# A change to a kernel

A Trainium2 kernel in Tile. Each change is traced through the code before it is run; then its result is given, and at the end why.

## The inputs

From the reference program:

~~~python
D_MODEL = 1024
BATCH = 1
SEQ = 256
DEPTH = 1
CHUNK = 64
Q_BLOCK = 2 * CHUNK
HEAD_DIM = 64
CONV_CH = 256
CONV_W = 3
SB_HEADS = 6
FOX_HEADS = 6
SB_DIM = SB_HEADS * HEAD_DIM
FOX_DIM = FOX_HEADS * HEAD_DIM
D_MIX = CONV_CH + SB_DIM + FOX_DIM
D_IN = 3 * CONV_CH + 3 * SB_DIM + 3 * FOX_DIM + FOX_HEADS
N_MOD = 6
N_EXPERTS = 32
TOP_K = 4
D_EXPERT = D_MODEL
SWIGLU_ALPHA = 1.702
SWIGLU_LIMIT = 7.0
EPS = 1e-6
kernel_name = 'hybrid_conv_stickbreak_fox_moe_adaln'
_drawn_inputs = setup_inputs
def setup_inputs(seed: int = 0) -> dict:
    key = jax.random.key(seed)
    ks = jax.random.split(key, 24)
    nrm = jax.random.normal
    f32 = jnp.float32
    L, D, E = DEPTH, D_MODEL, N_EXPERTS
    return {
        'x': nrm(ks[0], (BATCH, SEQ, D), f32),
        'c': nrm(ks[1], (BATCH, D), f32),
        'norm1_g': 1.0 + 0.05 * nrm(ks[2], (L, D), f32),
        'w_ada': 0.5 * D ** -0.5 * nrm(ks[3], (L, D, N_MOD * D), f32),
        'b_ada': 0.02 * nrm(ks[4], (L, N_MOD * D), f32),
        'w_in': D ** -0.5 * nrm(ks[5], (L, D, D_IN), f32),
        'conv_w': CONV_W ** -0.5 * nrm(ks[6], (L, CONV_W, CONV_CH), f32),
        'sb_q_g': 1.0 + 0.05 * nrm(ks[7], (L, HEAD_DIM), f32),
        'sb_k_g': 1.0 + 0.05 * nrm(ks[8], (L, HEAD_DIM), f32),
        'fox_q_g': 1.0 + 0.05 * nrm(ks[9], (L, HEAD_DIM), f32),
        'fox_k_g': 1.0 + 0.05 * nrm(ks[10], (L, HEAD_DIM), f32),
        'fox_f_b': 2.0 + 0.5 * nrm(ks[11], (L, FOX_HEADS), f32),
        'out_norm_g': 1.0 + 0.05 * nrm(ks[12], (L, D_MIX), f32),
        'w_out': D_MIX ** -0.5 * nrm(ks[13], (L, D_MIX, D), f32),
        'norm2_g': 1.0 + 0.05 * nrm(ks[14], (L, D), f32),
        'router_w': D ** -0.5 * nrm(ks[15], (L, D, E), f32),
        'router_b': 0.01 * nrm(ks[16], (L, E), f32),
        'w_mlp1': D ** -0.5 * nrm(ks[17], (L, E, D, 2 * D_EXPERT), f32),
        'b_mlp1': 0.01 * nrm(ks[18], (L, E, 2 * D_EXPERT), f32),
        'w_mlp2': D_EXPERT ** -0.5 * nrm(ks[19], (L, E, D_EXPERT, D), f32),
        'b_mlp2': 0.01 * nrm(ks[20], (L, E, D), f32),
    }
def setup_inputs(seed=0):
    import zlib
    import numpy as np
    out = dict(_drawn_inputs(seed))
    spreads = {}
    factors = {'sb_q_g': 5.896,
     'sb_k_g': 6.644,
     'fox_q_g': 6.262,
     'fox_k_g': 5.046,
     'router_b': 3.484,
     'b_mlp1': 28.214,
     'b_mlp2': 34.867}
    for name, (base, spread) in spreads.items():
        noise = np.random.default_rng([zlib.crc32(name.encode()), seed]).standard_normal(out[name].shape)
        drawn = base * np.exp(spread * noise) if base else spread * noise
        out[name] = __import__('jax').numpy.asarray(drawn.astype(out[name].dtype))
    for name, factor in factors.items():
        out[name] = (out[name] * factor).astype(out[name].dtype)
    return out
~~~

## The kernel

This version passes the check below. Parts that the changes do not touch are left out, as marked.

~~~python
# ... lines 1 to 5 stand in the diff
from concourse.masks import make_identity
from concourse._compat import with_exitstack
F32 = mybir.dt.float32
F32R = mybir.dt.float32r
BF16 = mybir.dt.bfloat16
I32 = mybir.dt.int32
U32 = mybir.dt.uint32
AF = mybir.ActivationFunctionType
ALU = mybir.AluOpType
AX = mybir.AxisListType
PSUM = bass.MemoryType.PSUM
P = 128
D = 1024
KD = D // P
S = 256
NT = S // P
NE = 32
TOPK = 4
HD = 64
EPS = 1e-6
BIG = -1.0e30
CH = 2048
KINDS = {"l": 7, "h": 8, "x": 2, "c": 3}
RING = "llllccchhhhhhxhhlllx"
CAP = 64
MORE = ((64, 32), (96, 64), (160, 64), (224, 32))
# ... lines 32 to 38 stand in the diff
def trunk(ctx: ExitStack, tc: tile.TileContext, x_d, p1_d, p2_d, be_d, ada_d, win_d, wout_d, w1_d, w2_d, out_d):
    nc = tc.nc
    const = ctx.enter_context(tc.tile_pool(name="const", bufs=1))
    ring = ctx.enter_context(tc.tile_pool(name="ring", bufs=2))
    tmp = ctx.enter_context(tc.tile_pool(name="tmp", bufs=2))
    sm = ctx.enter_context(tc.tile_pool(name="sm", bufs=2))
    psA = ctx.enter_context(tc.tile_pool(name="psA", bufs=2, space=PSUM))
    psB = ctx.enter_context(tc.tile_pool(name="psB", bufs=2, space=PSUM))
    def big(kind, name):
        return ring.tile([P, CH], F32, tag=kind, bufs=KINDS[kind], name=name)
    def t2k(name, dtype=F32):
        return tmp.tile([P, 512], dtype, tag="t2", name=name)
    def t4o(name):
        return tmp.tile([P, 1024], F32, tag="o", bufs=1, name=name)
    def t1k(name, tag="aT"):
        return sm.tile([P, 256], F32, tag=tag, name=name)
    def pa(name):
        return psA.tile([P, 2, 512], F32, tag="A", name=name)
    def pj(name):
        return psB.tile([P, 512], F32, tag="J", name=name)
    def pb(name):
        return psB.tile([P, 512], F32, tag="B", name=name)
    last = []
    def mm(out, lhsT, rhs, start, stop):
        last[:] = [nc.tensor.matmul(out, lhsT, rhs, start=start, stop=stop, skip_group_check=True).ins]
    def turn(out, in_):
        last[:] = [nc.tensor.transpose(out, in_, ident).ins]
    def queue(*stages):
        for stage in stages:
            with tc.issue_after(last[0]) if last else nullcontext():
                stage()
    def mm3(out, lhsT, rhs, start, stop):
        for i, j in ((0, 0), (0, 1), (1, 0)):
            mm(out, lhsT[i].bitcast(F32R), rhs[j].bitcast(F32R), start and i + j == 0, stop and i == 1)
    def load(src, name, p=P, kind="l"):
        t = big(kind, name)[0:p, 0:src.shape[1]]
        nc.sync.dma_start(t, src)
        return t
    def split(t, name):
        hi, lo = big("h", f"{name}h"), big("h", f"{name}l")
        for i in range(2):
            cs = slice(i * CH // 2, (i + 1) * CH // 2)
            nc.scalar.copy(hi[:, cs].bitcast(F32R), t[:, cs])
            nc.vector.tensor_tensor(lo[:, cs].bitcast(F32R), t[:, cs], hi[:, cs], op=ALU.subtract)
        return hi, lo
    def view(pair, pattern, **kw):
        return tuple(t.rearrange(pattern, **kw) for t in pair)
    nc.scalar.preload_act_table_set("natural_log_exp_and_others")
    p1 = sm.tile([P, NP1], F32, tag="ox", name="p1")
# ... lines 88 to 100 stand in the diff
    nones, LT, NGE, zero, BD = (masks[:, i, :] for i in range(5))
    ONGT = masks[:, 5:7, :]
    NSB = masks[:, 7:10, :]
    NFX = masks[:, 10:13, :]
# ... lines 105 to 111 left out
    LE = sm.tile([P, P], F32, tag="ox", name="LE")
    keep(LE, ones, 0.0, -1, ALU.is_ge)
# ... lines 114 to 117 left out
    for t, sign, op in ((NSB, -1, ALU.is_gt), (NFX, 1, ALU.is_ge)):
        nc.vector.memset(t[:, 1, :], 0.0)
        for b in (0, 2):
            keep(t[:, b, :], zero, BIG, sign, op)
# ... lines 122 to 131 stand in the diff
        nc.vector.tensor_copy(SELE[r, :], ident[r, r])
    SEL6 = SELE[:, 0:6]
    slots = const.tile([P, CAP + 32], F32, name="slots")
    iote = const.tile([P, NE], F32, name="iote")
    for t, base in ((slots, 1), (iote, 0)):
        n = t.shape[1]
        ints = t2k(f"iota{base}", I32)[:, 0:n]
        nc.gpsimd.iota(ints, pattern=[[1, n]], base=base, channel_multiplier=0)
        nc.vector.tensor_copy(t, ints)
    epsc = const.tile([P, 1], F32, name="epsc")
    nc.vector.memset(epsc, EPS)
    def rsqrt_mean(out, in_, n):
        nc.scalar.activation(out, in_, AF.Ln, scale=1.0 / n, bias=epsc)
        nc.scalar.activation(out, out, AF.Exp, scale=-0.5)
    hT2 = tuple(big("c", f"hT{i}").rearrange("p (k s) -> p k s", k=KD) for i in "hl")
    xn = big("x", "xn").rearrange("p (t d) -> p t d", t=NT)
# ... lines 148 to 190 stand in the diff
        ss = sm.tile([P, 1], F32, tag="ss", name=f"n1ss{t}")
# ... lines 192 to 199 stand in the diff
        for i in range(2):
            for t in range(NT):
# ... lines 202 to 215 stand in the diff
            nc.vector.tensor_scalar(hT[:, k, :], tr, s1[:, k:k + 1], t1[:, k:k + 1], op0=ALU.mult, op1=ALU.add)
            nc.scalar.copy(hT2[0][:, k, :].bitcast(F32R), hT[:, k, :])
            nc.vector.tensor_tensor(hT2[1][:, k, :].bitcast(F32R), hT[:, k, :], hT2[0][:, k, :], op=ALU.subtract)
    gains = const.tile([P, 4], F32, name="gains")
    nc.vector.tensor_copy(gains, p1[:, C_G:C_G + 4])
    for j in (0, 2):
        nc.vector.tensor_scalar(gains[:, j:j + 1], p1[:, C_G + j:C_G + j + 1], HD ** -0.5, None, op0=ALU.mult)
    class Proj:
        def __init__(self, c, ps=None):
            self.c, self.ps = c, pj(f"pr{c}") if ps is None else ps
            self.w = view(split(win[c], f"win{c}"), "p (k n) -> p k n", k=KD)
            self.k = 0
        def steps(self, n=KD):
# ... lines 229 to 237 left out
    def v_cols(ps, c):
        at = (c - 6) * S
        nc.scalar.copy(v[:, :, at:at + S], ps.rearrange("p (t n) -> p t n", t=NT))
    def qk_norm(ps, i):
        sq = t2k(f"qksq{i}")
# ... lines 243 to 246 left out
        mixer, pair = i // 3, i % 3
# ... lines 248 to 255 left out
        ps = pa(f"sb{pair}")
# ... lines 257 to 266 left out
        nc.scalar.activation(e, e, AF.Exp, scale=-1.0)
        nc.scalar.activation(e, e, AF.Ln, bias=1.0)
# ... lines 269 to 273 left out
    def sb_weights(ps, e, r):
# ... lines 275 to 277 left out
        for j in range(2):
            nc.vector.tensor_tensor(e[:, j, :], ps[:, j, 0:384], NSB.rearrange("p b s -> p (b s)"), op=ALU.add)
        nc.scalar.activation(e, e, AF.Exp)
        return e
    def values(w, chunk):
        ps = pb(f"pv{chunk}")
        head = 2 * (chunk - 2)
        for t in range(NT):
            for j in range(2):
                o = ps[64 * j:64 * j + 64, 0:256] if t == 0 else ps[64 * j:64 * j + 64, P:S]
                rhs = w[:, j, 0:256] if t == 0 else w[:, j, 256:384]
                mm(o, v[:, t, (head + j) * HD:(head + j + 1) * HD], rhs, t == 0, t == 1)
        sq = next(scratch)
        nc.scalar.copy(sq[:, 512:512 + S], ps[:, 0:S])
        nc.scalar.activation(sq[:, 0:S], sq[:, 512:512 + S], AF.Square)
        return sq
    def head_norm(sq, chunk):
        ps = pb(f"hnps{chunk}")
        mm(ps[:, 0:S], BD, sq[:, 0:S], True, True)
        rsqrt_mean(sq[:, 256:256 + S], ps[:, 0:S], HD)
        nc.vector.scalar_tensor_tensor(yT[:, chunk, :], sq[:, 512:512 + S], p1[:, C_ON + chunk:C_ON + chunk + 1],
                                       sq[:, 256:256 + S], op0=ALU.mult, op1=ALU.mult)
    logf = const.tile([P, NT, 6], F32, name="logf")
    def forget_gate():
        ps = pb("flog")
        for h in range(2):
            for j in range(4):
                k = 2 * j + h
                mm(ps[32 * j:32 * j + 32, :S], fw[:, 32 * k:32 * k + 32], hT[:, k, :], h == 0, h == 1)
        part = sm.tile([P, 256], F32, tag="part", name="flogp")
        nc.scalar.copy(part, ps[:, :S])
        ps = pb("flogt")
        for t in range(NT):
            mm(ps[:, 8 * t:8 * t + 6], part[:, t * P:(t + 1) * P], SEL6, True, True)
        f = sm.tile([P, NT, 6], F32, tag="f", name="f")
        g = sm.tile([P, NT, 6], F32, tag="f", name="g")
        nc.vector.tensor_tensor(f, ps[:, 0:16].rearrange("p (t n) -> p t n", t=NT)[:, :, 0:6],
                                p1[:, C_FB:C_FB + 6].rearrange("p (o n) -> p o n", o=1).to_broadcast([P, NT, 6]),
                                op=ALU.add)
        nc.scalar.activation(g, f, AF.Abs)
        nc.scalar.activation(g, g, AF.Exp, scale=-1.0)
        nc.scalar.activation(g, g, AF.Ln, bias=1.0)
        nc.vector.scalar_tensor_tensor(logf, f, 0.0, g, op0=ALU.min, op1=ALU.subtract)
    def fox_scores(pair):
        q, k = qk[1][:, 2 * pair, :], qk[1][:, 2 * pair + 1, :]
        tt = big("h", f"fxt{pair}")
        fa = tt[:, 0:512].rearrange("p (j t s) -> p j t s", j=2, t=2)
# ... lines 325 to 331 stand in the diff
                r = slice(64 * j, 64 * j + 64)
                if blk == 0:
                    mm(ps[:, j, 0:P], q[r, 0:P], k[r, 0:P], True, False)
                else:
                    mm(ps[:, j, P:384], q[r, P:S], k[r, :], False, False)
        for j in range(2):
            h = 2 * pair + j
            mm(ps[:, j, 0:P], fa[:, j, 0, :], GT, False, False)
            mm(ps[:, j, P:S], logf[:, 0, h:h + 1].to_broadcast([P, P]), GT, False, False)
            mm(ps[:, j, P:384], fa[:, j, 1, :], ONGT.rearrange("p b s -> p (b s)"), False, True)
        st = sm.tile([P, 2, 3, 2], F32, tag="st", name=f"st{pair}")
        for j in range(2):
            nc.vector.tensor_tensor(w[:, j, :], ps[:, j, 0:384], NFX.rearrange("p b s -> p (b s)"), op=ALU.add)
            for b, cols in ((0, slice(0, P)), (1, slice(P, 384))):
                nc.vector.tensor_reduce(st[:, j, 0, b:b + 1], w[:, j, cols], axis=AX.X, op=ALU.max)
            nc.vector.tensor_scalar(st[:, j, 0, :], st[:, j, 0, :], -1.0, None, op0=ALU.mult)
            for b, cols in ((0, slice(0, P)), (1, slice(P, 384))):
                nc.scalar.activation(w[:, j, cols], w[:, j, cols], AF.Exp, bias=st[:, j, 0, b:b + 1],
# ... lines 350 to 356 stand in the diff
        wT = tt[:, 0:768].rearrange("p (h s) -> p h s", h=2)
        for j in range(2):
            for b in range(3):
                turn(ps[:, j, b * P:(b + 1) * P], w[:, j, b * P:(b + 1) * P])
        nc.scalar.copy(wT, ps[:, :, 0:384])
        return wT
    def conv_taps(ps, b):
        tt = next(scratch)
        nc.scalar.copy(tt[:, 0:S], ps[:, 0:S])
        vp = tt[:, 256:256 + S + 2]
        nc.vector.memset(vp[:, 0:2], 0.0)
        nc.vector.tensor_mul(vp[:, 2:], tt[:, 0:S], ps[:, S:2 * S])
        cw = p1[:, C_CW + 3 * b:C_CW + 3 * b + 3]
        y = sm.tile([P, S], F32, tag="part", name=f"cy{b}")
        nc.vector.tensor_scalar(y, vp[:, 0:S], cw[:, 0:1], None, op0=ALU.mult)
        nc.vector.scalar_tensor_tensor(y, vp[:, 1:S + 1], cw[:, 1:2], y, op0=ALU.mult, op1=ALU.add)
        nc.vector.scalar_tensor_tensor(y, vp[:, 2:S + 2], cw[:, 2:3], y, op0=ALU.mult, op1=ALU.add)
        return y
    def conv_out(ps, y, b):
        sq = next(scratch)
        nc.vector.tensor_mul(sq[:, 512:512 + S], y, ps[:, b * S:(b + 1) * S])
        nc.scalar.activation(sq[:, 0:S], sq[:, 512:512 + S], AF.Square)
# ... lines 379 to 406 stand in the diff
            ops[t] = pa(f"op{t}")
        ps = ops[t]
        for i, k in enumerate(ks):
# ... lines 410 to 423 stand in the diff
        early[c] = Proj(c, ps)
    def steps(c, n=KD):
        early[c].steps(n - early[c].k)
    queue(lambda: turn1(0),
# ... lines 428 to 446 left out
          lambda: steps(0),
          lambda: steps(6),
          lambda: steps(1),
          lambda: begin(7, two_ps[:, 1, :]),
          lambda: steps(7))
    qk = [t.rearrange("p (i s) -> p i s", s=S) for t in (qkSB, big("h", "qkFX"))]
    yT = big("h", "yT").rearrange("p (k s) -> p k s", k=KD)
    for t in (qk[1], yT):
        nc.vector.tensor_copy(t[:, 0, 0:1], one)
    forget_gate()
    qk_norm(early[0].ps, 0)
    v_cols(early[6].ps, 6)
    qk_norm(early[1].ps, 1)
    v_cols(early[7].ps, 7)
# ... lines 461 to 537 stand in the diff
        y = t2k(f"n2j{t}{n}")
        nc.vector.tensor_mul(y, ops[t][:, n, :], g1[:, cs])
        nc.vector.tensor_add(xr[:, t, cs], xr[:, t, cs], y)
        nc.scalar.activation(y, xr[:, t, cs], AF.Square, accum_out=ss2[:, t, n:n + 1])
    rstd2 = const.tile([P, NT], F32, name="rstd2")
    def norm2(t):
        r = rstd2[:, t:t + 1]
        nc.vector.tensor_add(r, ss2[:, t, 0:1], ss2[:, t, 1:2])
        rsqrt_mean(r, r, D)
        nc.scalar.activation(xn2[:, t, 0:512], xr[:, t, 0:512], AF.Copy, scale=r)
        nc.vector.tensor_scalar(xn2[:, t, 512:D], xr[:, t, 512:D], r, None, op0=ALU.mult)
    h2T = {}
    def turned2(t):
        h2T[t] = (sm.tile([P, D], F32, tag="xg", bufs=1, name="h2T") if t else t4o("h2T0")).rearrange("p (k s) -> p k s", k=KD)
# ... lines 552 to 563 left out
    lg, mask, gi, top, idx, idf, tw, rs = [], [], [], [], [], [], [], []
    def router_tiles():
        all_ = t4o("router")
        at = 0
# ... lines 568 to 571 left out
    def logit(t):
        ps = pb(f"lg{t}")
# ... lines 574 to 577 left out
        part = sm.tile([P, 256], F32, tag="part", name=f"lgp{t}")
        nc.scalar.copy(part[:, 0:P], ps[:, 0:P])
        logits[t] = part
    def route(t):
        ps = pb(f"lgt{t}")
# ... lines 583 to 587 left out
        for i in range(TOPK):
            which = idf[t][:, i:i + 1]
            if i == 0:
                nc.vector.tensor_scalar(mask[t], iote, which, None, op0=ALU.is_equal)
            else:
                nc.vector.scalar_tensor_tensor(mask[t], iote, which, mask[t], op0=ALU.is_equal, op1=ALU.add)
    def gates(t):
        nc.vector.tensor_scalar(rs[t][:, 0:1], top[t][:, 0:1], -1.0, None, op0=ALU.mult)
        nc.scalar.activation(tw[t][:, 0:TOPK], top[t][:, 0:TOPK], AF.Exp, bias=rs[t][:, 0:1],
                             accum_out=rs[t][:, 1:2])
        nc.vector.reciprocal(rs[t][:, 2:3], rs[t][:, 1:2])
        nc.vector.tensor_scalar(tw[t][:, 0:TOPK], tw[t][:, 0:TOPK], rs[t][:, 2:3], None, op0=ALU.mult)
        for i in range(TOPK):
# ... lines 601 to 616 stand in the diff
    pos = const.tile([P, NT, NE], F32, name="pos")
    def place(t):
        ps = pb(f"pos{t}")[:, 0:NE]
        if t:
            mm(ps, one.to_broadcast([P, P]), mask[0], True, False)
        mm(ps, LE, mask[t], t == 0, True)
        nc.vector.tensor_tensor(pos[:, t, :], ps, mask[t], op=ALU.mult)
    def onehot(oh, base, m, es, pos):
        at = slots[:, base:base + m].rearrange("p (o c) -> p o c", o=1).to_broadcast([P, len(es), m])
        nc.vector.tensor_tensor(oh, at, bcast(pos[:, es[0]:es[0] + len(es)], m), op=ALU.is_equal)
    def gather(ps, oh, t, w):
        for k in range(KD):
            mm(ps[:, k * w:(k + 1) * w], xn2[:, t, k * P:(k + 1) * P], oh.rearrange("p e c -> p (e c)"),
               t == 0 and k * w % 512 == 0, t == NT - 1)
    def modulated2(xg, ps, w):
# ... lines 632 to 639 left out
        ps = pb(f"og{name}")
# ... lines 641 to 644 left out
    class Prepare:
        def __init__(self, e):
            self.e = e
            self.oh = sm.tile([P, NT, 2, CAP], F32, tag="part", name=f"oh{e}")
            self.ps = pa(f"xg{e}").rearrange("p b m -> p (b m)")
        def half(self, t):
            onehot(self.oh[:, t], 0, CAP, [self.e, self.e + 1], pos[:, t])
            gather(self.ps, self.oh[:, t], t, 2 * CAP)
        def rest(self):
            e = self.e
            xg = sm.tile([P, KD, 2, CAP], F32, tag="xg", bufs=1, name=f"xg{e}")
            modulated2(xg, self.ps, 2 * CAP)
            og = sm.tile([P, NT, 2, CAP], F32, tag="part", name=f"og{e}")
            ox = sm.tile([P, NT, 2, 32], F32, tag="ox", name=f"ox{e}")
            sc = sm.tile([P, S], F32, tag="sc", name=f"sc{e}")
            for t in range(NT):
# ... lines 661 to 667 stand in the diff
    def prepare(e):
        p = Prepare(e)
        for t in range(NT):
            p.half(t)
        p.rest()
    out_proj(1, range(KD), True, True, (0,))
# ... lines 674 to 680 left out
    out_proj(1, range(4, KD), False, True, (1,))
    residual(1, 1)
    p0 = Prepare(0)
    queue(lambda: place(0), lambda: gate_row(5, 0), lambda: turned2(1), lambda: norm2(1), lambda: logit(1), lambda: route(1), lambda: p0.half(0), lambda: gate_row(5, 1), lambda: place(1), lambda: gate_row(5, 2), lambda: p0.half(1), lambda: gate_row(5, 3))
    ps = pb("cnt")
    for t in range(NT):
        mm(ps[0:1, 0:NE], one, mask[t], t == 0, t == NT - 1)
    cnt = const.tile([1, NE], I32, name="cnt")
    p0.rest()
    nc.vector.tensor_copy(cnt, ps[0:1, 0:NE])
    w1s, w2s = {}, {}
    todo = [(e, i) for e in range(NE) for i in range(12)]
    def prefetch(n):
        for _ in range(min(n, len(todo))):
            e, i = todo.pop(0)
            t = big(RING[(12 * e + i) % len(RING)], f"we{e}_{i}")
# ... lines 697 to 715 stand in the diff
            a = t1k(f"a{name}", "partp")
        ln = a[:, 0:n]
        nc.vector.tensor_scalar(gl, u[:, 0:n], 7.0, None, op0=ALU.min)
        nc.scalar.activation(sg, gl, AF.Sigmoid, scale=1.702)
        nc.vector.tensor_scalar(ln, u[:, n:2 * n], 7.0, -7.0, op0=ALU.min, op1=ALU.max)
        nc.vector.scalar_tensor_tensor(ln, ln, 1.0, gl, op0=ALU.add, op1=ALU.mult)
        nc.vector.tensor_mul(ln, ln, sg)
        return ln
    def turned(ln, m, aT, name):
        n = 512 * m // P
        ps = pb(f"aT{name}")
        for j in range(n // P):
            turn(ps[:, j * P:(j + 1) * P], ln[:, j * P:(j + 1) * P])
# ... lines 729 to 735 stand in the diff
                jobs.append((aT[:, j, m * q:m * q + m], w2s[e][k // 2][:, k % 2 * D:(k % 2 + 1) * D]))
# ... lines 737 to 743 stand in the diff
            for h in range(2):
                mm(y[:, h, :], sc[:, t * P:(t + 1) * P], o[:, h * 512:h * 512 + 512], True, True)
            nc.vector.tensor_add(xr[:, t, :], xr[:, t, :], y.rearrange("p h m -> p (h m)"))
    def gather32(xg, oh, name):
        ps = pb(f"xg{name}")[:, 0:256]
        for t in range(NT):
            x = xn2[:, t, :].rearrange("p (k q i) -> p q k i", k=KD, q=4)
            for q in range(4):
                mm(ps[32 * q:32 * q + 32, :].rearrange("p (k i) -> p k i", k=KD), oh[:, t], x[:, q], t == 0, t == 1)
        nc.vector.transpose(xg.rearrange("p k c -> p (k c)"), ps)
        nc.vector.tensor_tensor(xg, xg, bcast(s2, 32), op=ALU.mult)
        nc.vector.tensor_tensor(xg, xg, bcast(t2, 32), op=ALU.add)
    def more(e, a, aT, base, m):
        name = f"{e}_{base}"
        n, c = D * m // P, P // m
        xg = t2k(f"xg{name}")[:, 0:KD * m].rearrange("p (k c) -> p k c", k=KD)
        og, sc = (t1k(f"{x}{name}", "part") for x in ("og", "sc"))
        og = og.rearrange("p (t e c) -> p t e c", t=NT, e=c)
        if base == CAP:
            oh = ready[e][2]
        else:
            oh = a[:, 0:NT * m].rearrange("p (t e c) -> p t e c", t=NT, e=1)
            past = sm.tile([P, NT, 1], F32, tag="past", bufs=1, name=f"past{name}")
            nc.vector.tensor_scalar(past, pos[:, :, e:e + 1], float(base), None, op0=ALU.subtract)
            for t in range(NT):
                onehot(oh[:, t], 0, m, [0], past[:, t])
            oh = oh[:, :, 0, :]
        if m == 32:
            gather32(xg, oh, name)
        else:
            ps = pa(f"xg{name}").rearrange("p b m -> p (b m)")
            for t in range(NT):
# ... lines 776 to 782 stand in the diff
        half = [slice(n // 2 * G % 256, n // 2 * G % 256 + n // 2) for G in range(2)]
        def inner_columns(G):
            first(us[:, G, :], e, G, xg, m, f"{name}_{G}", a[:, half[G]])
        def result(G):
            x = aT[:, half[G]].rearrange("p (j s) -> p j s", s=P)
            turned(a[:, half[G]], m, x, f"{name}_{G}")
            second(ps, e, G, x, m)
# ... lines 790 to 800 left out
        else:
            for q in range(c):
                r = slice(m * q, m * q + m)
                nc.vector.tensor_mul(o[r, :], ps[r, 0:n], g2[r, q % 2 * n:q % 2 * n + n])
        for t in range(NT):
            for i in range(c // 2):
                y = pa(f"y{name}_{t}{i}")
                for h in range(2):
                    r = slice(m * (2 * i + h), m * (2 * i + h) + m)
                    mm(y[:, h, 0:n], sc[r, t * P:(t + 1) * P], o[r, :], True, True)
                x = xr[:, t, 2 * i * n:2 * (i + 1) * n].rearrange("p (h n) -> p h n", h=2)
                nc.vector.tensor_add(x, x, y[:, :, 0:n])
    def if_more(n_e, e, a, aT, blocks=MORE):
        with tc.If(n_e > blocks[0][0]):
# ... lines 815 to 827 stand in the diff
        turned(a, CAP, aT[0], f"{e}_0")
        a = first(pj(f"u{e}_1"), e, 1, xg, CAP, f"{e}_1")
# ... lines 830 to 841 stand in the diff
        if e % 2 == 0:
            o = t4o(f"o{e}")
        for h in range(2):
            r = slice(64 * h, 64 * h + 64)
            nc.vector.tensor_mul(o[64 * (e % 2):64 * (e % 2) + 64, 512 * h:512 * h + 512], ps[r, :], g2[r, :])
        late = (o, sc, str(e)) if e % 2 else None
        del w1s[e], w2s[e]
    o, sc, _ = late
    ys = [pa(f"y{t}") for t in range(NT)]
    for h in range(2):
        cs = slice(512 * h, 512 * h + 512)
        for t in range(NT):
            mm(ys[t][:, h, :], sc[:, t * P:(t + 1) * P], o[:, cs], True, True)
            nc.vector.tensor_add(xr[:, t, cs], xr[:, t, cs], ys[t][:, h, :])
            (nc.sync, nc.scalar)[t].dma_start(out_d[t * P:(t + 1) * P, cs], xr[:, t, cs])
def _layout(inp):
    import numpy as np
    f = {k: np.asarray(v) for k, v in inp.items()}
    def cols(v, n=P):
# ... lines 861 to 868 stand in the diff
    fw = fw.reshape(KD, P, 32).transpose(1, 0, 2).reshape(P, KD * 32)
    p1 = np.concatenate([
        cols(f["c"][0]), cols(f["norm1_g"][0]), cols(f["norm2_g"][0]), cols(f["out_norm_g"][0]),
        f["conv_w"][0].reshape(3, 2, P).transpose(2, 1, 0).reshape(P, 6),
        twice(f["sb_q_g"][0]), twice(f["sb_k_g"][0]), twice(f["fox_q_g"][0]), twice(f["fox_k_g"][0]),
# ... lines 874 to 883 stand in the diff
    for m in range(2):
        q0 = 768 + m * 1152
        for pr in range(3):
            pick += [(q0 + 128 * pr, 128), (q0 + 384 + 128 * pr, 128)]
    pick += [(768 + 768, 384), (1920 + 768, 384)]
    pick += [(256, 128), (512, 128), (384, 128), (640, 128), (0, 256)]
    win = np.concatenate([w_in[:, a:a + n] for a, n in pick], axis=1)
# ... lines 891 to 898 stand in the diff
    }
def kernel(**inputs):
    import numpy as np
    import concourse.bacc as bacc
    from concourse.bass_utils import run_bass_kernel_spmd
    arrays = {f"in_{k}": np.ascontiguousarray(v) for k, v in _layout(inputs).items()}
    nc = bacc.Bacc("TRN2", target_bir_lowering=False, num_devices=1)
    args = [nc.dram_tensor(k, v.shape, mybir.dt.from_np(v.dtype), kind="ExternalInput").ap() for k, v in arrays.items()]
    args.append(nc.dram_tensor("out", (S, D), F32, kind="ExternalOutput").ap())
# ... lines 908 to 910 left out
    return r.results[0]["out"].reshape(1, S, D)
~~~

## The check

Each version is built for the chip and then run in the instruction-level simulator with its race detector on. The run must end, and the outputs must be finite and agree with the reference within bounds. A version can fail by a data race, a semaphore race, a deadlock, NaN or inf, wrong values, a read of memory that it has not written, or a refusal by the build. The simulator fills memory that was never written with NaN and refuses most reads of bytes that still belong to an earlier tile. Tile gives a tile its slot at its first write; tiles of one tag take their slots in the order in which the code first writes them, while other ready work may be reordered; a deadlock over slots is found when the kernel is built. The race detector takes semaphore waits and drains, with what follows from them, as order. Queue order serves between TensorE's matmuls and transposes, except in the row-tile case below; on another engine it does not order a compute instruction's write after an earlier compute instruction's read, whatever the distance. It also counts as data races, when nothing orders them, two engines on one PSUM bank and 32-partition quadrant, reads included; two matmuls from different row tiles of one tiling mode into one bank and quadrant; and two Pool instructions in which different Q7 cores both read or both write the same 16 partitions, the cores being counted from each operand's start partition. A wait on an engine's compute instruction covers its earlier compute instructions. Most reads of SBUF or PSUM bytes last written under another tensor's name are refused, padding included.

## Change 1, to the kernel above

~~~diff
--- before.py
+++ after.py
@@ -1,5 +1,5 @@
 import itertools
-from contextlib import ExitStack, nullcontext
+from contextlib import ExitStack, contextmanager, nullcontext
 import concourse.bass as bass
 import concourse.tile as tile
 from concourse import mybir
@@ -32,7 +32,6 @@
 C_C, C_N1, C_N2, C_ON, C_CW, C_G = 0, 8, 16, 24, 32, 38
 C_FB, C_RB, C_BC = 42, 48, 80
 NP1 = 128
-NB = 3 * D
 def bcast(ap, n):
     return ap.rearrange("p (a o) -> p a o", o=1).to_broadcast([ap.shape[0], ap.shape[1], n])
 @with_exitstack
@@ -88,13 +87,9 @@
     nc.scalar.dma_start(p1, p1_d)
     xr = const.tile([P, NT, D], F32, name="xr")
     nc.sync.dma_start(xr, x_d.rearrange("(t p) d -> p t d", p=P))
-    fw, ba, rw = (t1k(*n) for n in (("fw", "sc"), ("ba",), ("rw",)))
+    fw, rw = t1k("fw"), t1k("rw")
     ident = const.tile([P, P], F32, name="ident")
     make_identity(nc, ident)
-    ident3 = const.tile([3 * NE, NE], BF16, name="ident3")
-    for i in range(3):
-        r = slice(i * NE, (i + 1) * NE)
-        nc.vector.tensor_copy(ident3[r, :], ident[r, r])
     one = const.tile([P, 1], F32, name="one")
     nc.vector.memset(one, 1.0)
     masks = big("c", "masks").rearrange("p (n c) -> p n c", c=P)
@@ -122,10 +117,6 @@
     nc.vector.memset(BD, 0.0)
     nc.vector.memset(BD[0:64, 0:64], 1.0)
     nc.vector.memset(BD[64:128, 64:128], 1.0)
-    SEL = const.tile([P, 1], F32, name="SEL")
-    nc.vector.memset(SEL, 0.0)
-    for j in range(4):
-        nc.vector.memset(SEL[32 * j:32 * j + 1, :], 1.0)
     SELE = const.tile([P, NE], F32, name="SELE")
     for j in range(4):
         r = slice(32 * j, 32 * j + 32)
@@ -148,43 +139,47 @@
     hT = big("x", "hT").rearrange("p (k s) -> p k s", k=KD)
     qkSB = big("x", "qkSB")
     v = big("x", "v").rearrange("p (t n) -> p t n", t=NT)
-    ada, win, wout, raw = {}, {}, {}, {}
-    order = "a0 a4 w0 a1 a5 w6 a2 a6 a3 a7 p0 w1 w7 p1 p2 w2 w3 a8 a12 w4 a9 a16 w5 a10 a13 w8 a11 a17 b0 w9 a14 a18 w10 b1 a20 a15 w11 a19 a21 a22 a23 o1 o2 o3"
+    ada, win, wout = {}, {}, {}
+    order = "a0 a4 w0 a1 w6 a5 a2 a6 a3 a7 p0 w1 w7 p1 w2 w3 a8 a12 w4 a9 a16 w5 a10 a13 w8 a11 a17 w9 a14 a18 w10 a20 a15 w11 a19 a21 a22 a23 o1 o2 o3"
     for name in order.split():
         kind, c = name[0], int(name[1:])
         if kind == "p":
-            nc.sync.dma_start((fw, ba, rw)[c], p2_d[c])
-        elif kind == "b":
-            raw[c] = load(be_d[:, 2 * D * c:min(NB, 2 * D * c + 2 * D)], name, 3 * NE)
+            nc.sync.dma_start((fw, rw)[c], p2_d[c])
         else:
             tiles, src = {"a": (ada, ada_d), "w": (win, win_d), "o": (wout, wout_d)}[kind]
             tiles[c] = load(src[c], name)
-    parts = {}
+    be = const.tile([P, 768], F32, name="be")
+    nc.sync.dma_start(be, be_d)
     silu = const.tile([P, KD], F32, name="silu")
     nc.scalar.activation(silu, p1[:, C_C:C_C + KD], AF.Exp, scale=-1.0)
     nc.vector.tensor_scalar(silu, silu, 1.0, None, op0=ALU.add)
     nc.vector.reciprocal(silu, silu)
     nc.vector.tensor_mul(silu, silu, p1[:, C_C:C_C + KD])
-    def ada_pe(c, ps):
-        w = ada[c].rearrange("p (k n) -> p k n", k=KD)
-        for h in range(2):
-            for j in range(4):
-                k = 2 * j + h
-                mm(ps[32 * j:32 * j + 32, :], silu[:, k:k + 1].to_broadcast([P, 32]), w[:, k, :], h == 0, h == 1)
-    def ada_dve(c, part):
-        w = ada[c].rearrange("p (k n) -> p k n", k=KD)
-        nc.vector.tensor_scalar(part, w[:, 0], silu[:, 0:1], None, op0=ALU.mult)
-        for k in range(1, KD):
-            nc.vector.scalar_tensor_tensor(part, w[:, k], silu[:, k:k + 1], part, op0=ALU.mult, op1=ALU.add)
-    def ada_cols(m, c, cols, gain, ps, parts, add):
-        for i, part in enumerate(parts):
-            for j in range(2):
-                mm(ps[:, 2 * i + j:2 * i + j + 1], part[:, j * P:(j + 1) * P], add, True, True)
+    silu_row = t4o("silurow")
+    ps = pa("silurow").rearrange("p b n -> p (b n)")
+    for k in range(KD):
+        mm(ps[:, k * P:(k + 1) * P], silu[:, k:k + 1].to_broadcast([P, P]), ident, True, True)
+    nc.scalar.copy(silu_row[:, 0:512], ps[:, 0:512])
+    nc.vector.tensor_copy(silu_row[:, 512:D], ps[:, 512:D])
+    mods = const.tile([P, 6, KD], F32, name="mods")
+    bada = p1[:, C_BC:C_BC + 48].rearrange("p (m k) -> p m k", m=6)
+    def mod(m, c):
+        w = ada[4 * m + c].rearrange("p (i k) -> p i k", i=2)
+        for i in range(2):
+            k = 2 * c + i
+            nc.vector.scalar_tensor_tensor(w[:, i], w[:, i], 1.0, silu_row, op0=ALU.mult, op1=ALU.mult,
+                                           accum_out=mods[:, m, k:k + 1])
+    def biased(m, n, c):
         cs = slice(2 * c, 2 * c + 2)
-        bias = p1[:, C_BC + 8 * m:C_BC + 8 * m + 16].rearrange("p (m k) -> p m k", m=2)
-        nc.vector.tensor_tensor(cols[:, :, cs], ps.rearrange("p (m k) -> p m k", m=2), bias[:, :, cs], op=ALU.add)
-        nc.vector.scalar_tensor_tensor(cols[:, 1, cs], cols[:, 1, cs], 1.0, p1[:, gain + 2 * c:gain + 2 * c + 2],
+        nc.vector.tensor_tensor(mods[:, m:m + n, cs], mods[:, m:m + n, cs], bada[:, m:m + n, cs], op=ALU.add)
+    def shift_scale(m, c, gain):
+        biased(m, 2, c)
+        cs = slice(2 * c, 2 * c + 2)
+        nc.vector.scalar_tensor_tensor(mods[:, m + 1, cs], mods[:, m + 1, cs], 1.0, p1[:, gain + 2 * c:gain + 2 * c + 2],
                                        op0=ALU.add, op1=ALU.mult)
+    def on_rows(ps, m, c):
+        for i in range(2):
+            mm(ps[:, i * P:(i + 1) * P], mods[:, m, 2 * c + i:2 * c + i + 1].to_broadcast([P, P]), ident, True, True)
     xn2 = const.tile([P, NT, D], F32, name="xn2")
     scratch = itertools.cycle((xn2[:, 0, :], xn2[:, 1, :]))
     for t in range(NT):
@@ -192,8 +187,7 @@
         nc.scalar.activation(xn2[:, t, :], xr[:, t, :], AF.Square, accum_out=ss)
         rsqrt_mean(ss, ss, D)
         nc.vector.tensor_scalar(xn[:, t, :], xr[:, t, :], ss, None, op0=ALU.mult)
-    ts1 = const.tile([P, 2, KD], F32, name="ts1")
-    t1, s1 = ts1[:, 0, :], ts1[:, 1, :]
+    t1, s1 = mods[:, 0, :], mods[:, 1, :]
     turned1 = {}
     def turn1(c):
         turned1[c] = pb(f"hTps{c}").rearrange("p (k s) -> p k s", k=2)
@@ -202,14 +196,10 @@
                 k = 2 * c + i
                 turn(turned1[c][:, i, t * P:(t + 1) * P], xn[:, t, k * P:(k + 1) * P])
     def ada1(c):
-        parts[c] = pa(f"adaps{c}"), t2k(f"part{c}").rearrange("p (m n) -> p m n", m=2)
-        ps, part = parts[c]
         for m in range(2):
-            ada_pe(4 * m + c, ps[:, m, 0:256])
-        nc.scalar.copy(part, ps[:, :, 0:256])
+            mod(m, c)
+        shift_scale(0, c, C_N1)
     def modulated1(c):
-        ps, part = parts.pop(c)
-        ada_cols(0, c, ts1, C_N1, ps[:, 0, 256:260], (part[:, 0, :], part[:, 1, :]), SEL)
         for i in range(2):
             k = 2 * c + i
             tr = turned1[c][:, i, :]
@@ -325,7 +315,7 @@
         w = tt[:, 1024:1792].rearrange("p (h s) -> p h s", h=2)
         for j in range(2):
             for t in range(NT):
-                nc.vector.tensor_scalar(fa[:, j, t, :], LE, logf[:, t, 2 * pair + j:2 * pair + j + 1], None, op0=ALU.mult)
+                nc.scalar.activation(fa[:, j, t, :], LE, AF.Copy, scale=logf[:, t, 2 * pair + j:2 * pair + j + 1])
         ps = pa(f"fx{pair}")
         for blk in range(2):
             for j in range(2):
@@ -350,7 +340,7 @@
                                      accum_out=st[:, j, 1, b:b + 1])
             nc.vector.reciprocal(st[:, j, 2, :], st[:, j, 1, :])
             for b, cols in ((0, slice(0, P)), (1, slice(P, 384))):
-                nc.vector.tensor_scalar(w[:, j, cols], w[:, j, cols], st[:, j, 2, b:b + 1], None, op0=ALU.mult)
+                nc.scalar.activation(w[:, j, cols], w[:, j, cols], AF.Copy, scale=st[:, j, 2, b:b + 1])
         return tt, w
     def fox_weights(tt, w, pair):
         ps = pa(f"fxT{pair}")
@@ -379,28 +369,18 @@
         return sq
     g1 = sm.tile([P, D], F32, tag="xg", bufs=1, name="g1")
     g2 = const.tile([P, 512], F32, name="g2")
-    ts2 = const.tile([P, 2, KD], F32, name="ts2")
-    t2, s2 = ts2[:, 0, :], ts2[:, 1, :]
-    def rows(m, c):
-        ps = pb(f"adaps{m}{c}")[:, 0:256]
-        ada_pe(4 * m + c, ps)
-        parts[m, c] = t1k(f"part{m}{c}", "part" if m == 2 else "sc" if c < 2 else "partp")
-        nc.scalar.copy(parts[m, c], ps)
+    t2, s2 = mods[:, 3, :], mods[:, 4, :]
     def gate_row(m, c):
         ps = pb(f"row{m}{c}")[:, 0:256]
-        row = c if m == 2 else 4 + c
-        mm(ps, SEL.to_broadcast([P, P]), parts.pop((m, c)), True, False)
-        mm(ps, ident[:, row:row + 1].to_broadcast([P, P]), ba, False, True)
+        on_rows(ps, m, c)
         if m == 2:
             nc.scalar.copy(g1[:, 256 * c:256 * c + 256], ps)
         else:
             r = slice(0, 64) if c < 2 else slice(64, 128)
             nc.scalar.copy(g2[r, 256 * (c % 2):256 * (c % 2) + 256], ps[r, :])
-    def cols2(m, c):
-        parts[m, c] = xn2[:, m - 3, 768:D] if c % 2 else t1k(f"part{m}{c}", "partp")
-        ada_dve(4 * m + c, parts[m, c])
-    def mod2(c):
-        ada_cols(3, c, ts2, C_N2, pb(f"ac2{c}")[:, 0:4], [parts.pop((m, c)) for m in (3, 4)], one)
+    def gate_cols(m, c):
+        mod(m, c)
+        biased(m, 1, c)
     ops = {}
     def out_proj(t, ks, first=False, last=False, ns=(0, 1)):
         if t not in ops:
@@ -410,14 +390,6 @@
             for n in ns:
                 mm(ps[:, n, :], yT[:, k, t * P:(t + 1) * P], wout[k // 2][:, k % 2 * D + n * 512:k % 2 * D + (n + 1) * 512],
                    first and i == 0, last and i == len(ks) - 1)
-    be = const.tile([3 * NE, NB], BF16, name="be")
-    def biases(i):
-        r = raw[i]
-        cs = slice(2 * D * i, 2 * D * i + r.shape[1])
-        nc.scalar.copy(be[:, cs], r)
-        for p in (2 * NE, NE):
-            nc.vector.tensor_tensor(r[0:p], r[0:p], be[0:p, cs], op=ALU.subtract)
-            nc.scalar.copy(be[0:p, cs], r[0:p])
     two_ps = pa("pr17")
     early = {}
     def begin(c, ps=None):
@@ -461,77 +433,75 @@
     wout[0] = load(wout_d[0], "o0", kind="x")
     a2 = proj(2)
     s0 = sb_scores(0)
-    rows(2, 0)
-    cols2(3, 0)
+    gate_cols(2, 0)
+    mod(3, 0)
     a3 = proj(3)
     s1_ = sb_scores(1)
     qk_norm(a2, 2)
     gate_row(2, 0)
-    rows(2, 1)
+    gate_cols(2, 1)
     w0 = sb_weights(*s0)
-    cols2(4, 0)
+    mod(4, 0)
     a4 = proj(4)
     qk_norm(a3, 3)
     d0 = values(w0, 2)
     gate_row(2, 1)
-    rows(2, 2)
-    mod2(0)
+    gate_cols(2, 2)
+    shift_scale(3, 0, C_N2)
     w1 = sb_weights(*s1_)
     s2_ = sb_scores(2)
-    cols2(3, 1)
+    mod(3, 1)
     a5 = proj(5)
     head_norm(d0, 2)
     qk_norm(a4, 4)
     d1 = values(w1, 3)
     f0 = fox_scores(0)
     gate_row(2, 2)
-    rows(2, 3)
+    gate_cols(2, 3)
     w2 = sb_weights(*s2_)
-    cols2(4, 1)
+    mod(4, 1)
     a8 = proj(8)
     head_norm(d1, 3)
     qk_norm(a5, 5)
     v_cols(a8, 8)
     d2 = values(w2, 4)
     gate_row(2, 3)
-    mod2(1)
+    shift_scale(3, 1, C_N2)
     f1 = fox_scores(1)
     x0 = fox_weights(*f0, 0)
-    cols2(3, 2)
+    mod(3, 2)
     a9 = proj(9)
     head_norm(d2, 4)
     d3 = values(x0, 5)
     y0 = conv_taps(a9, 0)
     f2 = fox_scores(2)
     x1 = fox_weights(*f1, 1)
-    cols2(4, 2)
-    biases(0)
-    rows(5, 0)
+    mod(4, 2)
+    gate_cols(5, 0)
     a10 = proj(10)
     head_norm(d3, 5)
     d4 = values(x1, 6)
     y1 = conv_taps(a10, 1)
-    mod2(2)
-    rows(5, 1)
+    shift_scale(3, 2, C_N2)
+    gate_cols(5, 1)
     x2 = fox_weights(*f2, 2)
-    cols2(3, 3)
-    biases(1)
+    mod(3, 3)
     a11 = proj(11)
     head_norm(d4, 6)
     d5 = values(x2, 7)
-    rows(5, 2)
+    gate_cols(5, 2)
     d6 = conv_out(a11, y0, 0)
-    cols2(4, 3)
+    mod(4, 3)
     out_proj(0, (2, 3), first=True)
     head_norm(d5, 7)
     head_norm(d6, 0)
-    rows(5, 3)
+    gate_cols(5, 3)
     d7 = conv_out(a11, y1, 1)
     out_proj(0, (4, 5))
     head_norm(d7, 1)
-    mod2(3)
+    shift_scale(3, 3, C_N2)
     out_proj(0, (6, 7, 0, 1), last=True)
-    gate = const.tile([P, NT, NE], F32, name="gate")
+    weight = const.tile([P, NT, NE], F32, name="gate")
     ss2 = const.tile([P, NT, 2], F32, name="ss2")
     def residual(t, n):
         cs = slice(512 * n, 512 * n + 512)
@@ -601,16 +571,18 @@
             which = idf[t][:, i:i + 1]
             w = tw[t][:, i:i + 1]
             if i == 0:
-                nc.vector.tensor_scalar(gate[:, t, :], iote, which, w, op0=ALU.is_equal, op1=ALU.mult)
+                nc.vector.tensor_scalar(weight[:, t, :], iote, which, w, op0=ALU.is_equal, op1=ALU.mult)
             else:
                 nc.vector.tensor_scalar(gi[t], iote, which, w, op0=ALU.is_equal, op1=ALU.mult)
-                nc.vector.tensor_add(gate[:, t, :], gate[:, t, :], gi[t])
+                nc.vector.tensor_add(weight[:, t, :], weight[:, t, :], gi[t])
     rc = const.tile([P, NE], F32, name="rc")
+    rwk = rw.rearrange("p (k n) -> p k n", k=KD)
+    part = t1k("rcp", "part")
+    nc.vector.tensor_tensor(part.rearrange("p (k n) -> p k n", k=KD), rwk, bcast(t2, NE), op=ALU.mult)
+    nc.vector.tensor_reduce(rc, part.rearrange("p (k n) -> p n k", k=KD), axis=AX.X, op=ALU.add)
     ps = pb("rc")
-    for k in range(KD):
-        mm(ps[:, 0:NE], t2[:, k:k + 1].to_broadcast([P, P]), rw[:, NE * k:NE * (k + 1)], k == 0, k == KD - 1)
+    mm(ps[:, 0:NE], one.to_broadcast([P, P]), rc, True, True)
     nc.vector.tensor_tensor(rc, ps[:, 0:NE], p1[:, C_RB:C_RB + NE], op=ALU.add)
-    rwk = rw.rearrange("p (k n) -> p k n", k=KD)
     nc.vector.tensor_tensor(rwk, rwk, bcast(s2, NE), op=ALU.mult)
     for n in range(2):
         residual(0, n)
@@ -661,7 +633,7 @@
                 if e == 0:
                     gates(t)
                 onehot(ox[:, t], CAP, 32, [e, e + 1], pos[:, t])
-                nc.vector.tensor_tensor(og[:, t], self.oh[:, t], bcast(gate[:, t, e:e + 2], CAP), op=ALU.mult)
+                nc.vector.tensor_tensor(og[:, t], self.oh[:, t], bcast(weight[:, t, e:e + 2], CAP), op=ALU.mult)
             slots_first(sc, og, e)
             for i in range(2):
                 ready[e + i] = xg[:, :, i, :], sc, ox[:, :, i, :]
@@ -697,19 +669,19 @@
             nc.sync.dma_start(t, w1_d[e, i] if i < 8 else w2_d[e, i - 8])
             (w1s if i < 8 else w2s).setdefault(e, []).append(t)
     prefetch(len(RING))
-    def inner(x, m):
-        c = P // m // 2
-        return x.rearrange("p (h s c n) -> p h c s n", h=2, s=2, c=c), c
+    def expert_row(e, j, m):
+        return ident[:, 4 * e + j:4 * e + j + 1].to_broadcast([P, m])
     def first(u, e, G, xg, m, name, a=None):
         n = 512 * m // P
-        jobs = [(ident3[:, e:e + 1].to_broadcast([3 * NE, m]), be[:, G * D:(G + 1) * D])]
+        c = P // m // 2
+        out = [u[m * q:m * q + m, 0:2 * n].rearrange("p (s n) -> p s n", s=2) for q in range(P // m)]
+        for q, o in enumerate(out):
+            b = be[:, 0:512].rearrange("p (s c n) -> p c s n", s=2, c=c)
+            mm(o, expert_row(e, 2 * G + q // c, m), b[:, q % c], True, False)
         for k in range(KD):
-            jobs.append((xg[:, k], w1s[e][4 * G + k // 2][:, k % 2 * D:(k % 2 + 1) * D]))
-        for i, (lhsT, w) in enumerate(jobs):
-            w, c = inner(w, m)
-            for q in range(P // m):
-                mm(u[m * q:m * q + m, 0:2 * n].rearrange("p (s n) -> p s n", s=2), lhsT, w[:, q // c, q % c],
-                   i == 0, i == KD)
+            w = w1s[e][4 * G + k // 2][:, k % 2 * D:(k % 2 + 1) * D].rearrange("p (h s c n) -> p h c s n", h=2, s=2, c=c)
+            for q, o in enumerate(out):
+                mm(o, xg[:, k], w[:, q // c, q % c], False, k == KD - 1)
         t = t2k(f"sw{name}")
         gl, sg = t[:, 0:n], t[:, n:2 * n]
         if a is None:
@@ -729,7 +701,11 @@
         nc.scalar.copy(aT.rearrange("p j s -> p (j s)"), ps[:, 0:n])
     def second(ps, e, G, aT, m):
         n = D * m // P
-        jobs = [] if G else [(ident3[:, e:e + 1].to_broadcast([3 * NE, m]), be[:, 2 * D:3 * D])]
+        if G == 0:
+            for j in range(4):
+                q, at = j * 256 // n, j * 256 % n
+                mm(ps[m * q:m * q + m, at:at + 256], expert_row(e, j, m), be[:, 512:768], at == 0, False)
+        jobs = []
         k = 4 * G
         for q in range(P // m):
             for j in range(n // 2 // P):
@@ -737,7 +713,7 @@
                 k += 1
         for i, (lhsT, w) in enumerate(jobs):
             for q in range(P // m):
-                mm(ps[m * q:m * q + m, 0:n], lhsT, w[:, q * n:(q + 1) * n], G == 0 and i == 0, G == 1 and i == len(jobs) - 1)
+                mm(ps[m * q:m * q + m, 0:n], lhsT, w[:, q * n:(q + 1) * n], False, G == 1 and i == len(jobs) - 1)
     def scatter(o, sc, name):
         for t in range(NT):
             y = pa(f"y{name}_{t}")
@@ -776,7 +752,7 @@
                 gather(ps, oh[:, t].rearrange("p (e c) -> p e c", e=1), t, m)
             modulated2(xg.rearrange("p k (e c) -> p k e c", e=1), ps, m)
         for t in range(NT):
-            nc.vector.tensor_scalar(og[:, t], oh[:, t:t + 1, :].to_broadcast([P, c, m]), gate[:, t, e:e + 1], None, op0=ALU.mult)
+            nc.vector.tensor_scalar(og[:, t], oh[:, t:t + 1, :].to_broadcast([P, c, m]), weight[:, t, e:e + 1], None, op0=ALU.mult)
         slots_first(sc, og, name)
         us = pa(f"u{name}")
         ps = pa(f"o{name}")[:, 0, :]
@@ -815,13 +791,26 @@
             more(e, a, aT, *blocks[0])
             if blocks[1:]:
                 if_more(n_e, e, a, aT, blocks[1:])
+    def overflow(e):
+        n_e = nc.values_load(cnt[0:1, e:e + 1], min_val=0, max_val=S)
+        if_more(n_e, e, t1k(f"am{e}", "partp"), t1k(f"aTm{e}"))
+    @contextmanager
+    def behind_branch():
+        traced = nc.cur_bb.bb.instructions
+        n, branch = len(traced), traced[-1].name
+        yield
+        for i in traced[n:]:
+            if i.engine == mybir.EngineType.PE:
+                tc.add_manual_dep(i, branch, mybir.DependencyInfo(mybir.DependencyClass.NoSync, mybir.DependencyReason.DATA))
     late = None
     for e in range(NE):
         if e:
             prefetch(4)
         xg, sc, _ = ready[e]
         aT = [t1k(f"aT{e}_{G}").rearrange("p (j s) -> p j s", j=2) for G in range(2)]
-        with tc.issue_after(last[0]) if e else nullcontext():
+        if e == 0:
+            overflow(e)
+        with tc.issue_after(last[0]) if e else behind_branch():
             a = first(pj(f"u{e}_0"), e, 0, xg, CAP, f"{e}_0")
         if late:
             scatter(*late)
@@ -830,12 +819,9 @@
         if e % 2 and e + 1 < NE:
             prepare(e + 1)
         ps = pj(f"o{e}")
+        second(ps, e, 0, aT[0], CAP)
         if e:
-            second(ps, e, 0, aT[0], CAP)
-        n_e = nc.values_load(cnt[0:1, e:e + 1], min_val=0, max_val=S)
-        if_more(n_e, e, t1k(f"am{e}", "partp"), t1k(f"aTm{e}"))
-        if e == 0:
-            second(ps, e, 0, aT[0], CAP)
+            overflow(e)
         prefetch(8)
         turned(a, CAP, aT[1], f"{e}_1")
         second(ps, e, 1, aT[1], CAP)
@@ -861,8 +847,6 @@
         return v.reshape(-1, n).T
     def rows(v, n):
         return np.broadcast_to(v.reshape(1, -1), (P, n))
-    def pad(v):
-        return np.concatenate([v, np.zeros((P - v.shape[0], v.shape[1]), np.float32)], 0)
     w_in = f["w_in"][0]
     twice = lambda v: np.concatenate([v, v]).reshape(P, 1)
     fw = np.concatenate([w_in[:, 3072:], np.zeros((D, 26), np.float32)], axis=1)
@@ -874,10 +858,9 @@
         rows(f["fox_f_b"][0], 6), rows(f["router_b"][0], NE),
         cols(f["b_ada"][0]),
     ], axis=1)
-    b1 = f["b_mlp1"][0].reshape(NE, 4, 256, 2).transpose(0, 1, 3, 2).reshape(NE, 2 * D)
-    be = np.concatenate([np.concatenate([b1, f["b_mlp2"][0]], axis=1)] * 3)
+    b1 = f["b_mlp1"][0].reshape(NE, 4, 256, 2).transpose(0, 1, 3, 2).reshape(NE * 4, 512)
+    be = np.concatenate([b1, f["b_mlp2"][0].reshape(NE * 4, 256)], axis=1)
     rw = f["router_w"][0].reshape(KD, P, NE).transpose(1, 0, 2).reshape(P, KD * NE)
-    ba = pad(f["b_ada"][0].reshape(6, 4, 256)[2::3].reshape(8, 256))
     w1 = f["w_mlp1"][0].reshape(NE, KD // 2, 2, P, 2, 2, 256, 2)
     w1 = w1.transpose(0, 4, 1, 3, 2, 5, 7, 6).reshape(NE, 8, P, CH)
     pick = []
@@ -891,8 +874,8 @@
     def blocks(w, n):
         return w.reshape(KD, P, -1, n).transpose(2, 1, 0, 3).reshape(-1, P, KD * n)
     return {
-        "x": f["x"][0], "p1": p1, "p2": np.stack([fw, ba, rw]), "be": be,
-        "ada": blocks(f["w_ada"][0], 256), "win": blocks(win, 256),
+        "x": f["x"][0], "p1": p1, "p2": np.stack([fw, rw]), "be": be,
+        "ada": f["w_ada"][0].reshape(D, 24, 2, P).transpose(1, 3, 2, 0).reshape(24, P, CH), "win": blocks(win, 256),
         "wout": f["w_out"][0].reshape(4, 2, P, D).transpose(0, 2, 1, 3).reshape(4, P, CH),
         "w1": w1,
         "w2": f["w_mlp2"][0].reshape(NE, 4, 2, P, D).transpose(0, 1, 3, 2, 4).reshape(NE, 4, P, CH),
~~~

### Trace

1. Inventory of the diff, in order.
 - Imports: `contextmanager`. `NB`, `ident3` and `SEL` go.
 - `fw`, `rw` both take tag "aT" (2 slots); `ba` goes.
 - Load order drops b0, b1 and p2 and swaps w6 with a5. `be` becomes F32 [128,768] in const.
 - New `silu_row` (tag "o", bufs=1), new PSUM tile "silurow" (tag "A"), new `mods` [P,6,8], and `mod`/`biased`/`shift_scale`/`on_rows`.
 - `fa` and the softmax scaling move from VectorE to ScalarE.
 - `gate_cols` replaces `rows`; `rc` gets a product, a reduce and one matmul; `gate` is renamed `weight`.
 - `first`/`second` take biases through `expert_row`. `overflow` moves for e=0, and `behind_branch` is added. `_layout` repacks be, ada and p2.

2. Ada layout. Host: `reshape(D, 24, 2, P).transpose(1, 3, 2, 0)` gives block b, partition p, i, d, with source column 256b+128i+p. The kernel views 2048 as (i k), so `w[:, i]` is 1024 values of d, and the result goes to `mods[:, m, 2c+i]`. For m=4, c=3, i=1 the block is 19 and the column is 4864+128+p = 4·1024+7·128+p, which is right.

3. `silu_row`. `silu[:, k:k+1]` broadcast is lhsT and ident is rhs, so out[r,n] = silu[n,k] on every row and column 128k+n is d. Each bank gets four matmuls with start=True. Does the last one spoil the earlier three? A start clears bits and not data, and the columns are disjoint. ScalarE then reads bank 0 and VectorE bank 1, so no bank is shared.

4. `mod` writes `w[:, i]` in place over the DMA'd bytes, with both inputs in SBUF starting in quadrant 0 and F32 throughout, and `accum_out` to a [P,1] F32 column. Default accumulation is taken as a sum over the free dim; the Trainium skill says VectorE ops can write out an accumulator, but not this op's reduction choice. `biased` reads only the columns just written: ada1(0) writes columns 0,1 of m=0 and m=1, and `biased(0,2,0)` reads those four. `bada` columns 80+8m+k match `cols(b_ada)`, ending at 128 = NP1. `shift_scale` then forms (x+1)·gain on m+1.

5. Is every column present before `t2`/`s2` are used? mod(3,c) and mod(4,c) for c=0..3 each precede shift_scale(3,c), the last being mod(4,3) before shift_scale(3,3). gate_cols(2,c) and (5,c) precede their gate_row. `on_rows` gives ps[r,n]=mods[n,m,k], two disjoint 128-column pieces, matching the g1 and g2 copies.

6. Ring "l", 7 slots. Positions: a0 0, a4 1, w0 2, a1 3, w6 4, a5 5, a2 6, a6 7, a3 8, a7 9. A tile at position n needs n−6 earlier releases. Middle trip: gate_cols(5,1) reads a21 (33) with a15, w11 and a19 still unread, so four tiles are held. End: o1 (36) is needed while only a23 among the earlier ones is open. No cycle. The queue lines that order ada1 are left out, but the early positions leave slack.

7. Tag "o", bufs=1: `silu_row`'s last reader is gate_cols(5,3). `h2T0` and `router` are called through code placed after that, so the slot frees in code order. Tag "aT": fw is last read in forget_gate and rw in the router. aTm0 and aT0_0 come later, so both slots free.

8. p2: host stack is [fw, rw]; p0 goes to fw and p1 to rw, each [128,256]. `be` is queued on sync after the listed loads, waits on no slot, and is first read by the experts. Space: the old be was 6144 B per partition, the new one 3072 B, mods 192 B; SBUF use falls.

9. ScalarE Copy with a [P,1] scale: norm2 already has that form. `fa` reads LE and logf, both written. In-place scaling of `w` follows the reciprocal into `st`, so a tracked cross-engine dependency holds it. Values are unchanged.

10. `rc`. `part` = rw·t2 as (k n), and the view "p n k" reduced over X gives [P,32]. The ones matmul sums over partitions, the same total as the eight old matmuls. The old `rwk` scaling by s2 comes after the product reads rw. `rc` is overwritten after `ps` is read, which follows PE's read of it. The "part" tag: cy0 and cy1 ended in conv_out, and lgp0 comes after. Closed.

11. `first`. The host row 4e+j holds [s,256]. m=64: c=1, n=256, q=0,1 select rows 4e+2G and 4e+2G+1, b[:,0] is [P,2,256]. m=32: c=2, n=128, q=3 selects j=2G+1 and c-half 1. The old index G·1024+h·512+s·256+c·n+i agrees. Each q starts on its own quadrants, then KD matmuls accumulate, with stop at k=7. All use 128 rows, so no different row tiles.

12. `second`, G=0. m=64, n=512: j=0..3 give (q,at) = (0,0),(0,256),(1,0),(1,256), start only at 0. Does at=256 add to stale data? PSUM in the Trainium skill: `first_mm` clears the whole 2 KiB bank on the written quadrants, so columns 256–511 have clear bits and overwrite. m=32, n=256: q=j, at=0, each starting. Later jobs all use False, and G=0 always precedes G=1.

13. Overflow at e=0 now precedes `first`. Its inputs include ready[0] from p0.rest(), cnt, be, and w1/w2 of expert 0 from `prefetch(20)`. None of those slots waits on an expert. Slots: psA is free once xg0 is read; "part" holds oh0/og0, last read in rest; "partp" am0 comes before a0_0. For e>0 the order stays second, overflow. With a_1 live, am takes a_0's slot after `turned`.

14. `behind_branch` takes `traced[-1].name` and adds NoSync edges from the PE instructions of `first` to it. These edges point back to an earlier instruction, so on their own they form no cycle. `add_manual_dep` is called without `reason`; whether that is optional, and whether the last traced item exists and is the branch, is unseen builder behaviour. `last[0]` is refreshed by `first`'s matmuls before the next use.

15. Removed names. `parts`, `raw`, `SEL`, `ba`, `inner`, `ident3`, `gate` and `pad` have no printed use left; left-out lines cannot be checked.

16. Weighing. No printed line leads to a fault. The riskiest new access is the bias at `at=256` with start False, closed by the whole-bank clear of the `at == 0` matmul. The residual risk is a build refusal at `accum_out` or `behind_branch`. The forecast is a pass.

Verdict before the run: it passes the check (chance of passing: 82 in 100).

### Result

The version passed the check.

## Why change 1 passed

A near version deadlocked:

~~~text
DeadlockException: Deadlock detected!
Tile modT10_289 (needed by I-290, InstMatmult from kernel.py::63) is waiting for a slot of tag 'B' of pool 'psB' (bufs=2); all of that tag's slots are held by hTps0_259, hTps1_284.
Tile qkFX_597 (needed by I-600, InstTensorCopy from kernel.py::458) is waiting for a slot of tag 'h' of pool 'ring' (bufs=8); all of that tag's slots are held by win0h_278, win0l_279, win1h_465, win1l_466, win6h_327, win6l_328, win7h_543, win7l_544.
Tile a10_182 (needed by I-183, InstDMACopy from kernel.py::75) is waiting for a slot of tag 'l' of pool 'ring' (bufs=7); all of that tag's slots are held by a5_150, a6_154, a7_158, w2_166, w3_168, w4_174, w5_180.
[cut]
~~~

From that version to this one (the hunks that bear on the fault; 20 others are left out):

~~~diff
--- before.py
+++ after.py
@@ -29,5 +29,4 @@
 RING = "llllccchhhhhhxhhlllx"
 CAP = 64
-ON_PE = (4, 5, 6, 7)
 MORE = ((64, 32), (96, 64), (160, 64), (224, 32))
 C_C, C_N1, C_N2, C_ON, C_CW, C_G = 0, 8, 16, 24, 32, 38
@@ -175,19 +170,4 @@
             nc.vector.scalar_tensor_tensor(w[:, i], w[:, i], 1.0, silu_row, op0=ALU.mult, op1=ALU.mult,
                                            accum_out=mods[:, m, k:k + 1])
-    def mod_pe(m, c):
-        w = ada[4 * m + c].rearrange("p (k n) -> p k n", k=KD)
-        ps = pb(f"mod{m}{c}")
-        for h in range(2):
-            for j in range(4):
-                k = 2 * j + h
-                mm(ps[32 * j:32 * j + 32, 0:256], silu[:, k:k + 1].to_broadcast([P, 32]), w[:, k, :], h == 0, h == 1)
-        part = t1k(f"mod{m}{c}", "part")
-        nc.scalar.copy(part, ps[:, 0:256])
-        def turned_back():
-            ps = pb(f"modT{m}{c}")[:, 0:2]
-            for j in range(2):
-                mm(ps[:, j:j + 1], part[:, j * P:(j + 1) * P], SEL, True, True)
-            nc.vector.tensor_copy(mods[:, m, 2 * c:2 * c + 2], ps)
-        return turned_back
     def biased(m, n, c):
         cs = slice(2 * c, 2 * c + 2)
@@ -216,14 +196,9 @@
                 k = 2 * c + i
                 turn(turned1[c][:, i, t * P:(t + 1) * P], xn[:, t, k * P:(k + 1) * P])
-    mods1 = {}
     def ada1(c):
-        mods1[c] = [mod_pe(m, c) for m in range(2) if 4 * m + c in ON_PE]
         for m in range(2):
-            if 4 * m + c not in ON_PE:
-                mod(m, c)
+            mod(m, c)
+        shift_scale(0, c, C_N1)
     def modulated1(c):
-        for m in mods1[c]:
-            m()
-        shift_scale(0, c, C_N1)
         for i in range(2):
             k = 2 * c + i
~~~

The fragile place is the start-up chain around tag "B" of `psB`, which has two slots. `turn1` puts the transposed input into `hTps0` and `hTps1`. Each slot is released only after `modulated1(c)` has read `tr` with the scale `s1` and shift `t1`. In this version `ada1(c)` calls `mod(m, c)` and `shift_scale(0, c, C_N1)`. These run on VectorE and write `mods` in SBUF, so `modulated1` allocates no PSUM tile before reading `tr`.

The near version had `ON_PE = (4, 5, 6, 7)`, so the m=1 columns went through `mod_pe`. Its `turned_back`, called at the head of `modulated1`, asked for `pb(f"modT{m}{c}")`. The message names that tile: `modT10` waits for tag "B", held by `hTps0` and `hTps1`. `hTps0` can be released only after the `tensor_scalar` that needs the columns `modT10` was to deliver, which closes the cycle. The `qkFX` wait on tag "h" and the `a10` wait on tag "l" are likely knock-on: those slots hold `win` splits and weights queued behind it.

The kernel before the change transposed its columns into `ps[:, 0, 256:260]` of the `adaps` tile in `psA`, so it needed no further "B" slot. The rule, that a tile waits until a slot of its tag is free, comes from the message.

The trace in hindsight. Recounted: a21 at 33 and o1 at 36 on tag "l", a `RING` of 20, column 4992 in step 2, and 6144 B against 3072 B in step 8.

Step 6 closed the weight ring, but no step counted tag "B" while `hTps0` and `hTps1` were live; step 5 checked that columns were written before use, not slots. The main slot risk was thus passed over.

Step 6 leaned on left-out `queue` lines, step 7 on left-out callers of `h2T0` and `router`, and step 10 on an unprinted `logit(0)`. Steps 4 and 14 left builder behaviour open. The pass settles, for build and simulator, that `accum_out` sums here and that `add_manual_dep` works without `reason`. A chip run is not run.

To carry over. When work moves between TensorE and VectorE, count the slots of each PSUM tag held at that point, and check that no function must obtain another slot of a tag whose slots are all held before it can release one of them.
